# A change to a kernel

A Trainium2 kernel in Tile. Each change is traced through the code before it is run; then its result is given, and at the end why.

## The inputs

From the reference program:

~~~python
D_MODEL = 1024
BATCH = 1
SEQ = 1024
DEPTH = 2
CHUNK = 64
Q_BLOCK = 128
NORM_EPS = 1e-6
SB_HEADS = 8
SB_HEAD_DIM = 64
SB_WIDTH = SB_HEADS * SB_HEAD_DIM
POOL_WINDOWS = (2, 4, 8, 16)
POOL_GROUPS = len(POOL_WINDOWS)
POOL_WIDTH = D_MODEL - SB_WIDTH
POOL_GROUP_DIM = POOL_WIDTH // POOL_GROUPS
EVEN_IN_WIDTH = 3 * SB_WIDTH + POOL_WIDTH
EVEN_MIX_WIDTH = SB_WIDTH + POOL_WIDTH
GLA_HEADS = 4
GLA_KEY_WIDTH = D_MODEL // 2
GLA_VALUE_WIDTH = D_MODEL
GLA_KEY_DIM = GLA_KEY_WIDTH // GLA_HEADS
GLA_VALUE_DIM = GLA_VALUE_WIDTH // GLA_HEADS
GLA_GATE_RANK = 16
GLA_TAU = 16.0
ODD_IN_WIDTH = 2 * GLA_KEY_WIDTH + 2 * GLA_VALUE_WIDTH + GLA_GATE_RANK
FFN_HIDDEN = 2816
CONV_WIDTH = 3
N_EVEN = (DEPTH + 1) // 2
N_ODD = DEPTH // 2
kernel_name = "hybrid_stickbreak_pool_gla_convffn"
_drawn_inputs = setup_inputs
def setup_inputs(seed: int = 0) -> dict:
    key = jax.random.key(seed)
    ks = jax.random.split(key, 20)
    f32 = jnp.float32
    def nrm(k, shape, scale):
        return jax.random.normal(k, shape, f32) * scale
    return {
        "x": nrm(ks[0], (BATCH, SEQ, D_MODEL), 1.0),
        "mix_norm_even": 1.0 + nrm(ks[1], (N_EVEN, D_MODEL), 0.02),
        "w_in_even": nrm(ks[2], (N_EVEN, D_MODEL, EVEN_IN_WIDTH), D_MODEL ** -0.5),
        "sb_q_gain": 1.0 + nrm(ks[3], (N_EVEN, SB_HEAD_DIM), 0.02),
        "sb_k_gain": 1.0 + nrm(ks[4], (N_EVEN, SB_HEAD_DIM), 0.02),
        "pool_w": nrm(ks[5], (N_EVEN, POOL_GROUPS, POOL_GROUP_DIM, POOL_GROUP_DIM), POOL_GROUP_DIM ** -0.5),
        "pool_scale": 1.0 + nrm(ks[6], (N_EVEN, POOL_WIDTH), 0.1),
        "w_out_even": nrm(ks[7], (N_EVEN, EVEN_MIX_WIDTH, D_MODEL), EVEN_MIX_WIDTH ** -0.5),
        "mix_norm_odd": 1.0 + nrm(ks[8], (N_ODD, D_MODEL), 0.02),
        "w_in_odd": nrm(ks[9], (N_ODD, D_MODEL, ODD_IN_WIDTH), D_MODEL ** -0.5),
        "gla_w_a2": nrm(ks[10], (N_ODD, GLA_GATE_RANK, GLA_KEY_WIDTH), GLA_GATE_RANK ** -0.5),
        "gla_b_a": nrm(ks[11], (N_ODD, GLA_KEY_WIDTH), 0.01),
        "gla_o_gain": 1.0 + nrm(ks[12], (N_ODD, GLA_VALUE_DIM), 0.02),
        "w_out_odd": nrm(ks[13], (N_ODD, GLA_VALUE_WIDTH, D_MODEL), GLA_VALUE_WIDTH ** -0.5),
        "ffn_norm": 1.0 + nrm(ks[14], (DEPTH, D_MODEL), 0.02),
        "ffn_w_up": nrm(ks[15], (DEPTH, D_MODEL, 2 * FFN_HIDDEN), D_MODEL ** -0.5),
        "ffn_conv_w": nrm(ks[16], (DEPTH, CONV_WIDTH, 2 * FFN_HIDDEN), CONV_WIDTH ** -0.5),
        "ffn_conv_b": nrm(ks[17], (DEPTH, 2 * FFN_HIDDEN), 0.01),
        "ffn_w_down": nrm(ks[18], (DEPTH, FFN_HIDDEN, D_MODEL), FFN_HIDDEN ** -0.5),
    }
def setup_inputs(seed=0):
    import zlib
    import numpy as np
    out = dict(_drawn_inputs(seed))
    spreads = {}
    factors = {'mix_norm_even': 2.816,
     'sb_q_gain': 8.0,
     'sb_k_gain': 8.0,
     'mix_norm_odd': 3.473,
     'gla_b_a': 22.145,
     'gla_o_gain': 21.871,
     'ffn_norm': 2.878,
     'ffn_conv_b': 6.012}
    for name, (base, spread) in spreads.items():
        noise = np.random.default_rng([zlib.crc32(name.encode()), seed]).standard_normal(out[name].shape)
        drawn = base * np.exp(spread * noise) if base else spread * noise
        out[name] = __import__('jax').numpy.asarray(drawn.astype(out[name].dtype))
    for name, factor in factors.items():
        out[name] = (out[name] * factor).astype(out[name].dtype)
    return out
~~~

## The kernel

This version passes the check below. Parts that the changes do not touch are left out, as marked.

~~~python
import itertools
from contextlib import ExitStack
from types import SimpleNamespace
import numpy as np
import concourse.bass as bass
import concourse.tile as tile
from concourse import mybir
from concourse.masks import make_identity
from concourse._compat import with_exitstack
F32 = mybir.dt.float32
R32 = mybir.dt.float32r
AF = mybir.ActivationFunctionType
ALU = mybir.AluOpType
P = 128
T = 1024
D = 1024
KT = D // P
NT = T // P
EPS = 1e-6
MASK = 1e30
HEADS = 8
HD = 64
NPAIR = HEADS // 2
POOLG = 4
HALO = 16
GH = 4
GDK = 128
GDV = 256
RANK = 16
NCH = T // 64
TAU = 16.0
FH = 2816
FT = FH // P
FGROUP = 2
C_MIXE = 0
C_FFN0 = 8
C_MIXO = 16
C_FFN1 = 24
C_QG = 32
C_KG = 33
C_PS = 34
C_BA = 38
C_OG = 42
C_CONV = 44
NPAR = C_CONV + 2 * 4 * 2 * FT
# ... lines 46 to 68 left out
):
    nc = tc.nc
    V, S, G, PE = nc.vector, nc.scalar, nc.gpsimd, nc.tensor
    PSUM = bass.MemoryType.PSUM
    ctx.enter_context(tc.manual_schedule(engines={mybir.EngineType.PE}))
    const = ctx.enter_context(tc.tile_pool(name="const", bufs=1))
    wpool = ctx.enter_context(tc.tile_pool(name="wpool", bufs=2))
    hpool = ctx.enter_context(tc.tile_pool(name="hpool", bufs=16))
    small = ctx.enter_context(tc.tile_pool(name="small", bufs=2))
    xpool = ctx.enter_context(tc.tile_pool(name="xpool", bufs=11))
    psum = ctx.enter_context(tc.tile_pool(name="psum", bufs=1, space=PSUM))
    dram = ctx.enter_context(tc.tile_pool(name="dram", bufs=1, space=bass.MemoryType.DRAM))
    def slot(dtype, name):
        return xpool.tile([P, T], dtype, tag="x", name=name)
    turns = {}
    def share_out(**uses):
        turns.clear()
        turns.update({u: itertools.cycle(b) for u, b in uses.items()})
    def bank(tag):
        return psum.tile([P, 512], F32, tag=f"bank{next(turns[tag])}", name=tag)
    share_out(lin=(0, 1), z=(2, 3), t=(4, 5), d=(6, 7))
    HALVES = [slice(0, 512), slice(512, 1024)]
    ORDER = [0, 4, 1, 5, 2, 6, 3, 7]
    def load_split(src, pool=None, tags=("whi", "wlo", "wraw"), eng=None, nb=2, raw=None, parts=None,
                   fetched=None):
        srcs = src if isinstance(src, list) else [src]
        n = sum(a.free_size() for a in srcs)
        pool = pool or wpool
        if fetched is not None:
            raw = fetched
        elif raw is None:
            raw = (pool if len(tags) > 2 else wpool).tile([P, n], F32, tag=tags[2] if len(tags) > 2 else "wraw",
                                                      name="wraw", bufs=2 if "draw" in tags else 1)
        hi = pool.tile([P, n], R32, tag=tags[0], name="whi", bufs=nb)
        lo = pool.tile([P, n], R32, tag=tags[1], name="wlo", bufs=nb)
        def fetch(cs):
            if not isinstance(src, list):
                nc.sync.dma_start(raw[:, cs], src[:, cs])
                return
            c = 0
            for a in src:
                to = raw[:, c:c + a.free_size()]
                nc.sync.dma_start(to if len(a.shape) == 2 else to.rearrange("p (m k) -> p m k", k=a.shape[2]), a)
                c += a.free_size()
        def part(cs):
            if fetched is None:
                fetch(cs)
            S.copy(hi[:, cs], raw[:, cs])
            (eng or V).tensor_tensor(lo[:, cs], raw[:, cs], hi[:, cs].bitcast(F32), op=ALU.subtract)
        if parts is not None:
            parts.extend(lambda cs=cs: part(cs) for cs in HALVES)
        else:
            part(slice(0, n))
        return hi, lo
    def mm3(out, w, a, first, last):
        (wh, wl), (ah, al) = w, a
        n = len(out)
        for i in range(n):
            PE.matmul(out[i], wh, ah[i], start=first, stop=False)
        for i in range(n):
            PE.matmul(out[i], wh, al[i], start=False, stop=False)
        for i in range(n):
            PE.matmul(out[i], wl, ah[i], start=False, stop=last)
    def halves(t):
        return [t[:, cs] for cs in HALVES]
    def run(*gens):
        for g in gens:
            for _ in g:
                pass
    class Filler:
        def __init__(self):
            self.gens, self.debt = [], 0.0
        def add(self, *gens):
            self.gens += gens
# ... lines 143 to 176 left out
    def primed(gen, load):
        c = next(gen)
        load()
        yield c
        yield from gen
    def linear(src, h, evac, tag, ks=None, eng=None, late=None):
        w = load_split(src, eng=eng) if not isinstance(src, tuple) else src
        ks = ks or list(range(KT))
        ps = [bank(tag), bank(tag)]
        for n, k in enumerate(ks):
            sl = slice(k * P, (k + 1) * P)
            mm3(ps, (w[0][:, sl], w[1][:, sl]), (halves(h[k][0]), halves(h[k][1])),
                n == 0, n == len(ks) - 1)
            yield 1.3
        if late is not None:
            late.append(lambda: [evac(cs, p) for cs, p in zip(HALVES, ps)])
            return
        for cs, p in zip(HALVES, ps):
            evac(cs, p)
    def linear_h(src, h, evac, ks=None, eng=None, tag="lin"):
        w = load_split(src, eng=eng) if not isinstance(src, tuple) else src
        ks = ks or list(range(KT))
        for cs in HALVES:
            ps = bank(tag)
            for n, k in enumerate(ks):
                sl = slice(n * P, (n + 1) * P)
                mm3([ps], (w[0][:, sl], w[1][:, sl]), ([h[k][0][:, cs]], [h[k][1][:, cs]]),
                    n == 0, n == len(ks) - 1)
                yield 0.65
            evac(cs, ps)
    class Norm:
        def __init__(self, gain_col, acc_tile, sq_tile, add_eng=None):
            self.col, self.acc_tile, self.sq_tile = gain_col, acc_tile, sq_tile
            self.h, self.add_eng = [], add_eng
        def add(self, x, parts=None):
            k = len(self.h)
            hi = hpool.tile([P, T], R32, tag="h", name="h_hi")
            lo = hpool.tile([P, T], R32, tag="h", name="h_lo")
            g = pcol(self.col + k)
            for cs in parts or [slice(0, T)]:
                S.activation(hi[:, cs], x[:, cs], AF.Copy, scale=g)
                V.scalar_tensor_tensor(lo[:, cs], x[:, cs], g, hi[:, cs].bitcast(F32), op0=ALU.mult,
                                       op1=ALU.subtract)
            self.h.append((hi, lo))
            if k == 0:
                self.acc = self.acc_tile()
                S.activation(self.acc, x, AF.Square)
                return
            sq = self.sq_tile()
            S.activation(sq, x, AF.Square)
            (self.add_eng or (V if k == KT - 1 else G)).tensor_tensor(self.acc, self.acc, sq, op=ALU.add)
        def stats(self, tag):
            st = bank(tag)
            for j in range(NT):
                PE.matmul(st[:, 2 * j:2 * j + 2], self.acc[:, j * P:(j + 1) * P], ones[:, 0:2],
                          start=True, stop=True, skip_group_check=True)
            rt = small.tile([P, NT], F32, tag="rt", name="rt")
            S.activation(rt, st[:, 0:2 * NT].rearrange("p (j c) -> p j c", c=2)[:, :, 0],
                         AF.Sqrt, scale=1.0 / D, bias=epsc)
            V.reciprocal(rstd_tok, rt)
            self.dg = self.sq_tile()
            V.tensor_tensor(self.dg.rearrange("p (j m) -> p j m", m=P),
                            ident.unsqueeze(1).to_broadcast([P, NT, P]),
                            rstd_tok.unsqueeze(2).to_broadcast([P, NT, P]), op=ALU.mult)
        def spread(self, tags):
            for cs in HALVES:
                bc = bank(next(tags))
                PE.matmul(bc, ones, self.dg[:, cs], start=True, stop=True)
                S.copy(rstd_bc[:, cs], bc)
    class NormBlocks(Norm):
        def __init__(self, layer, gain_col, acc_tile, sq_tile):
            Norm.__init__(self, gain_col, acc_tile, sq_tile)
            self.layer, self.n = layer, 0
            self.b11, self.b12, self.b21, self.b22 = [], [], [], []
        def block(self, src, g=None):
            t = hpool.tile([P, T], R32, tag="h", name="blk")
            hi, lo = t[:, 0:512], t[:, 512:T]
            S.activation(hi, src, AF.Copy, scale=g)
            V.scalar_tensor_tensor(lo, src, g, hi.bitcast(F32), op0=ALU.mult, op1=ALU.subtract)
            return t
        def add(self, m, x):
            xs[m] = dram.tile([P, T], F32, tag=f"xs{self.layer}_{m}", name="xs")
            nc.sync.dma_start(xs[m], x)
            g = pcol(self.col + m)
            if m < KT // 2:
                self.b11.append(self.block(x[:, 0:512], g))
                self.b12.append(self.block(x[:, 512:T], g))
            else:
                self.b21.append(self.block(x[:, 0:512], g))
                self.b22.append(self.block(x[:, 512:T], g))
            self.n += 1
            sq = self.acc_tile() if self.n == 1 else self.sq_tile()
            S.activation(sq, x, AF.Square)
            if self.n == 1:
                self.part = sq
            elif self.n < KT - 1:
                G.dma_start(self.part, sq, accum_op=ALU.add)
            elif self.n == KT - 1:
                self.acc = sq
            else:
                V.tensor_tensor(self.acc, self.acc, sq, op=ALU.add)
                V.tensor_tensor(self.acc, self.acc, self.part, op=ALU.add)
            if m < KT // 2:
                S.activation(x, x, AF.Copy, scale=g)
    prm = const.tile([P, NPAR], F32, name="prm")
    nc.sync.dma_start(prm[:, 0:C_CONV], par[:, 0:C_CONV])
    cntc = const.tile([P, 4, 16], F32, name="cntc")
    ident = const.tile([P, P], F32, name="ident")
    make_identity(nc, ident)
    ones = const.tile([P, P], F32, name="ones")
    G.memset(ones, 1.0)
    epsc = const.tile([P, 1], F32, name="epsc")
    G.memset(epsc, EPS)
    ind2 = const.tile([P, 2], F32, name="ind2")
# ... lines 291 to 293 left out
    rstd_bc = const.tile([P, T], F32, name="rstd_bc")
    rstd_tok = const.tile([P, NT], F32, name="rstd_tok")
    nbig = const.tile([P, P], R32, name="nbig")
    later = const.tile([P, P], R32, name="later")
    def pcol(c):
        return prm[:, c:c + 1]
    ev = ExitStack()
    ep = ev.enter_context(tc.tile_pool(name="even", bufs=2, reuse_waits="tile"))
    def etile(tag, dtype=F32, n=T, bufs=2):
        return ep.tile([P, n], dtype, tag=tag, name=tag, bufs=bufs)
# ... lines 304 to 307 left out
    S.activation(nbig, ident, AF.Copy, scale=-MASK)
    norm = Norm(C_MIXE, lambda: slot(F32, "nacc"), lambda: etile("kl"), V)
# ... lines 310 to 353 left out
    loaded = {}
    def load(name, src, **kw):
        loaded[name] = load_split(src, **kw)
    def qk_prep(p, start=None, then=None):
        if start is not None:
            qg = slot(F32, "qg")
        else:
            pair = qd, kd = [[dram.tile([P, T], F32, tag=f"{n}{p}_{i}", name=n) for i in range(2)] for n in "qk"]
        sc = small.tile([P, 2, NT, 2], F32, tag="sc", name="sc")
        sqs = {}
        def square(i, cs, ps):
            sqs[i, cs.start] = sq = etile("sq", F32, 512, 2)
            S.activation(sq, ps, AF.Square)
        def stats(i):
            st = bank("t" if start is None else "d")
            for j in range(NT):
                sq = sqs[i, 512 * (j // 4)]
                PE.matmul(st[:, 2 * j:2 * j + 2], sq[:, (j % 4) * P:(j % 4 + 1) * P], ind2,
                          start=True, stop=True, skip_group_check=True)
            rb = rstd_tok.unsqueeze(2).to_broadcast([P, NT, 2])
            V.tensor_tensor(sc[:, i], st[:, 0:16].rearrange("p (j c) -> p j c", c=2), rb, op=ALU.mult)
            V.tensor_tensor(sc[:, i], sc[:, i], rb, op=ALU.mult)
        def q_evac(cs, ps):
            g = pcol(C_QG)
            if start is not None:
                S.activation(qg[:, cs], ps, AF.Copy, scale=g)
                square(0, cs, ps)
                return
            t = etile("hq", R32, T, 1)
            S.activation(t[:, 0:512], ps, AF.Copy, scale=g)
            V.scalar_tensor_tensor(t[:, 512:T], ps, g, t[:, 0:512].bitcast(F32), op0=ALU.mult, op1=ALU.subtract)
            square(0, cs, ps)
            for i in range(2):
                nc.sync.dma_start(qd[i][:, cs], t[:, HALVES[i]].bitcast(F32))
        kg = etile("kg", F32, T, 1)
        def k_evac(cs, ps):
            S.activation(kg[:, cs], ps, AF.Copy, scale=pcol(C_KG))
            square(1, cs, ps)
# ... lines 392 to 412 left out
        S.activation(sf, sf, AF.Sqrt, scale=1.0 / HD, bias=epsc)
        V.reciprocal(sf, sf)
        V.tensor_tensor(sc, sc, rstd_tok.unsqueeze(1).unsqueeze(3).to_broadcast([P, 2, NT, 2]), op=ALU.mult)
        qsc = small.tile([P, 2, NT * 2], F32, tag="qsc", name="qsc", bufs=3)
# ... lines 417 to 428 left out
        for i, cs in enumerate(HALVES):
# ... lines 430 to 457 left out
        for cs in parts:
# ... lines 459 to 496 left out
    def pool_out(g, late=False):
        ob = o_b[g]
        gh, gl = load_split(poolw[g], ep, ("gh", "gl"), nb=1, fetched=praw[g])
        if late:
            ph, pl = (hpool.tile([P, T], R32, tag="h", name=n) for n in ("ph", "pl"))
        else:
            ph, pl = (wpool.tile([P, T], R32, tag=t, name=n) for t, n in (("whi", "ph"), ("wlo", "pl")))
# ... lines 504 to 507 left out
        for cs in HALVES:
# ... lines 509 to 512 left out
        if not late:
            o_d[g] = dram.tile([P, T], F32, tag=f"ob{g}", name="ob")
# ... lines 515 to 517 left out
    first, last = [5, 6, 0, 1, 2, 7], [4, 3]
    def out_w(m):
        return [woe[m][:, P:6 * P], wol[0][:, m * P:(m + 1) * P]]
    def split_h(k):
        if k - NPAIR in o_d:
            return load_split(o_d[k - NPAIR], hpool, ("h", "h"), nb=16, eng=G)
        src = o_a[k] if k < NPAIR else o_b[k - NPAIR]
        mh = hpool.tile([P, T], R32, tag="h", name="mh")
        ml = hpool.tile([P, T], R32, tag="h", name="ml")
        S.copy(mh, src)
        V.tensor_sub(ml, src, mh.bitcast(F32))
        return mh, ml
# ... lines 530 to 563 left out
    def out_tile(m, w, both=False):
        x[m] = slot(F32, "x")
        nc.sync.dma_start(x[m], xT[m * P:(m + 1) * P, :])
        for css in [HALVES] if both else [[cs] for cs in HALVES]:
            pss = [bank("lin") for _ in css]
            for n, k in enumerate((0, 7, 6, 1, 2, 5)):
                sl = slice(first.index(k) * P, (first.index(k) + 1) * P)
                mm3(pss, (w[0][:, sl], w[1][:, sl]), [[t[:, cs] for cs in css] for t in mix[k]], n == 0, n == 5)
                yield 0.65 * len(css)
            for cs, ps in zip(css, pss):
                V.tensor_tensor(x[m][:, cs], x[m][:, cs], ps, op=ALU.add)
# ... lines 575 to 608 left out
        S.activation(z, z, AF.Sigmoid, scale=qsc[:, 0, col:col + 1])
    def weights(u):
        n, pt, z, first_ = u.n, u.pt, u.z, u.above is None
        if not first_:
            V.tensor_copy(pt[:, n:n + 1], u.above.pt[:, 0:1])
        pr = pt[:, 0:n][:, ::-1]
        V.tensor_tensor_scan(pr, pr, z[:, ::-1], 1.0 if first_ else u.above.pt[:, 0:1],
                             op0=ALU.mult, op1=ALU.bypass)
        u.bt = etile("bt", F32, 512, 2)
        V.tensor_tensor(u.bt[:, 0:n], z, pt[:, 1:n + 1], op=ALU.mult)
    def transpose(u):
# ... lines 620 to 623 left out
        at = u.grp["at"]
        if u.c not in at:
            at[u.c] = (ep.tile([P, 4, 256], R32, tag="ath", name="ath"),
                       ep.tile([P, 4, 256], R32, tag="atl", name="atl"))
# ... lines 628 to 632 left out
    def outputs(grp):
        p, a, g, at = grp["p"], grp["a"], grp["g"], grp["at"]
# ... lines 635 to 644 left out
        vl = small.tile([P, 256], F32, tag="ov", name="ov", bufs=1)
# ... lines 646 to 651 left out
        pss = [bank("lin"), bank("lin"), bank("t"), bank("t")]
# ... lines 653 to 658 left out
        for cs, ps in zip(HALVES, pss[0:2]):
            q_evac(cs, ps)
        for cs, ps in zip(HALVES, pss[2:4]):
# ... lines 662 to 674 left out
    share_out(lin=(0, 1), z=(2, 3, 6), t=(4, 5), d=(7,))
    def pool_pair(g, then):
        return [(pool_in(g, lambda: load(("x", g - 1), wxb[g - 1], eng=G)), 10.4), (pool_in(g - 1, then), 10.4)]
# ... lines 678 to 687 left out
    RATES = [0.915, 0.656, 0.822, 0.93, 0.975, 0.8, 0.743]
    F1, F2 = 0.442, 0.5
    FIX = 0
# ... lines 691 to 696 left out
    LAG = 2
    N = len(units)
    for s in range(-LAG, N):
# ... lines 700 to 728 left out
        fl.fill(rate * (1 - F1 - F2))
    w_last = load_split(out_w(KT - 1), ep, ("qs", "kh"))
    fl.drain()
    outputs(pend)
    mix[NPAIR - 1] = split_h(NPAIR - 1)
    run(out_tile(KT - 1, w_last))
    share_out(lin=(0, 1), z=(2, 3), t=(4, 5), d=(6, 7))
    xs = [None] * KT
    norm = NormBlocks(0, C_FFN0, lambda: slot(F32, "nacc"), lambda: slot(F32, "nsq"))
    ws = [load_split([woe[:, :, 0:P].rearrange("m p k -> p m k")]), load_split(wol[1])]
    ev.close()
    def add_tiles(ws, acts, tags, ms):
        n = len(ws)
        pss = {m: [bank(next(tags)), bank(next(tags))] for m in ms}
        for i, cs in enumerate(HALVES):
            for m in ms:
                sl = slice(m * P, (m + 1) * P)
                for k in range(n):
                    mm3([pss[m][i]], (ws[k][0][:, sl], ws[k][1][:, sl]),
                        ([acts[k][0][:, cs]], [acts[k][1][:, cs]]), k == 0, k == n - 1)
                V.tensor_tensor(x[m][:, cs], x[m][:, cs], pss[m][i], op=ALU.add)
    def accumulate(ws, acts, tags, after=None):
        for m in range(KT):
            add_tiles(ws, acts, tags, [m])
            if after is not None:
                after(m)
    def winograd(up, nm, wt, us, tm):
        T0, T1 = HALVES
        def ut(name, n=T, dtype=R32):
            return up.tile([P, n], dtype, name=name, tag=name)
        raw_g, s12, s34 = (ut(n, T, F32) for n in ("raw_g", "s12", "s34"))
        s12h, s12l, s34h, s34l, a22 = (ut(n) for n in ("s12h", "s12l", "s34h", "s34l", "a22"))
        A, raws = {}, {}
        def load_g(i):
            nc.sync.dma_start(raw_g, wt(i)[1])
        def load_a(i):
            raws[i] = wpool.tile([P, T], F32, tag="wraw", name="wraw", bufs=1)
            nc.sync.dma_start(raws[i], wt(i)[0])
        def load_s4(i):
            nc.sync.dma_start(s34[:, T1], wt(i)[0][:, T1])
        loads = (load_g, load_a, load_s4)
        def sums(i):
            V.tensor_tensor(s12[:, T0], raw_g[:, T0], raw_g[:, T1], op=ALU.add)
            V.tensor_tensor(s12[:, T1], raws[i][:, T0], s12[:, T0], op=ALU.subtract)
            G.dma_start(s34[:, T1], s12[:, T1], accum_op=ALU.add)
            V.tensor_tensor(s34[:, T0], raws[i][:, T0], raw_g[:, T0], op=ALU.subtract)
        def split_a11(i, to=None):
            A[i] = to or [wpool.tile([P, T], R32, tag=n, name=n) for n in ("whi", "wlo")]
            split(*A[i], raws[i])
        def split(hi, lo, src):
            S.copy(hi, src)
            V.tensor_sub(lo, src, hi.bitcast(F32))
        def split_s12():
            split(s12h, s12l, s12)
        def split_s34():
            split(s34h, s34l, s34)
        def split_a22():
            split(a22[:, T0], a22[:, T1], raw_g[:, T1])
        def prod(a, rt, ps, first=True):
            for k in range(4):
                sl = slice(k * P, (k + 1) * P)
                (wh, wl), (ah, al) = (a[0][:, sl], a[1][:, sl]), (rt[k][:, T0], rt[k][:, T1])
                for n, (w, m) in enumerate(((wh, ah), (wh, al), (wl, ah))):
                    PE.matmul(ps, w, m, start=first and k == 0 and n == 0, stop=k == 3 and n == 2,
                              skip_group_check=True)
        ngain = small.tile([P, 4], F32, tag="ngain", name="ngain", bufs=1)
        S.activation(ngain, prm[:, nm.col + 4:nm.col + 8], AF.Copy, scale=-1.0)
        rhs = {n: [None] * 4 for n in ("T1", "T2", "T3", "T4")}
        def rblock(n, k):
            if n == "T4" and k < 3:
                t = slot(R32, "T4")
            elif n == "T1":
                t = hpool.tile([P, T], R32, tag="h", name="blk")
            else:
                t = ut(f"{n}_{k}")
            src = {"T1": x[k][:, T0], "T3": x[k][:, T1], "T2": x[k + 4][:, T1], "T4": x[k + 4][:, T0]}[n]
            split(t[:, T0], t[:, T1], src)
            rhs[n][k] = t
        def rsums(k):
            lo_, hi_, g, ng = x[k], x[k + 4], pcol(nm.col + k + 4), ngain[:, k:k + 1]
            V.tensor_tensor(lo_[:, T0], lo_[:, T1], lo_[:, T0], op=ALU.subtract)
            V.scalar_tensor_tensor(lo_[:, T1], hi_[:, T1], g, lo_[:, T1], op0=ALU.mult, op1=ALU.subtract)
            V.scalar_tensor_tensor(hi_[:, T1], hi_[:, T1], ng, lo_[:, T0], op0=ALU.mult, op1=ALU.add)
            V.scalar_tensor_tensor(hi_[:, T0], hi_[:, T0], g, hi_[:, T1], op0=ALU.mult, op1=ALU.add)
        def scaled(dst, cs):
            V.tensor_tensor(dst, dst, rstd_bc[:, cs], op=ALU.mult)
        class Pair:
            def __init__(self, i):
                self.i = i
                tmp, self.ua, self.ug = tm[i % 2], us[2 * i % 3], us[(2 * i + 1) % 3]
                self.p1, self.u2, self.u3 = tmp[:, T0], tmp[:, T1], tmp[:, T0]
                self.A, self.B, self.C, self.D = (bank(t) for t in ("lin", "z", "t", "d"))
            def P1(self):
                self.ah, self.al = A.pop(self.i)
                prod((self.ah, self.al), nm.b11, self.A)
                S.copy(self.p1, self.A)
            def P5(self):
                prod((s12h[:, T0], s12l[:, T0]), rhs["T1"], self.B)
            def P6(self):
                prod((s12h[:, T1], s12l[:, T1]), rhs["T2"], self.A, False)
                S.copy(self.u2, self.A)
            def P2(self):
                prod((self.ah[:, T1], self.al[:, T1]), nm.b21, self.C)
                V.tensor_tensor(self.ua[:, T0], self.p1, self.C, op=ALU.add)
            def P7(self):
                prod((s34h[:, T0], s34l[:, T0]), rhs["T3"], self.A, False)
                S.copy(self.u3, self.A)
                V.tensor_tensor(self.ug[:, T1], self.u3, self.B, op=ALU.add)
            def P4(self):
                prod((a22[:, T0], a22[:, T1]), rhs["T4"], self.D)
            def D21(self):
                V.tensor_tensor(self.ug[:, T0], self.u3, self.D, op=ALU.add)
            def P3(self):
                prod((s34h[:, T1], s34l[:, T1]), nm.b22, self.B, False)
                V.tensor_tensor(self.ua[:, T1], self.u2, self.B, op=ALU.add)
        return SimpleNamespace(**{n: v for n, v in locals().items() if n in WNAMES.split()})
    WNAMES = 'load_g load_a load_s4 sums split split_a11 split_a22 split_s12 split_s34 rblock rsums scaled Pair raw_g s12 s34 s12h s12l s34h s34l'
    def ffn(layer, nm, after, ow, mixt, onward=None):
        ev = ExitStack()
        up = ev.enter_context(tc.tile_pool(name=f"up{layer}", bufs=1, reuse_waits="tile"))
        T0, T1 = HALVES
        def raw_a(i):
            raw = wpool.tile([P, T], F32, tag="wraw", name="wraw", bufs=1)
            nc.sync.dma_start(raw, wup[layer, i])
            hi = wpool.tile([P, T], R32, tag="whi", name="whi")
            lo = wpool.tile([P, T], R32, tag="wlo", name="wlo")
            S.copy(hi, raw)
            V.tensor_sub(lo, raw, hi.bitcast(F32))
            return raw, hi, lo
        us, tm = [], []
        w = winograd(up, nm, lambda i: (wup[layer, i], wup[layer, FT + i]), us, tm)
        sums, split, split_a11, split_a22 = w.sums, w.split, w.split_a11, w.split_a22
        split_s12, split_s34, load_g, load_a, load_s4 = w.split_s12, w.split_s34, w.load_g, w.load_a, w.load_s4
        rblock, rsums, scaled, Pair = w.rblock, w.rsums, w.scaled, w.Pair
        s12, s34, s12h, s12l, s34h, s34l = w.s12, w.s34, w.s12h, w.s12l, w.s34h, w.s34l
        loads = (load_g, load_a, load_s4)
        def conv(m, u, c):
            b = C_CONV + (layer * 2 * FT + m) * 4
            S.activation(c, u, AF.Identity, scale=pcol(b + 2), bias=pcol(b + 3))
            V.scalar_tensor_tensor(c[:, 1:], u[:, :T - 1], pcol(b + 1), c[:, 1:],
                                   op0=ALU.mult, op1=ALU.add)
            V.scalar_tensor_tensor(c[:, 2:], u[:, :T - 2], pcol(b), c[:, 2:],
                                   op0=ALU.mult, op1=ALU.add)
        AHEAD = 3
        first = []
        for i, hl, raw, tag in ((0, (s12h, s12l), s12, "lin"), (FT, (s34h, s34l), s34, "z")):
            nc.sync.dma_start(raw, wup[layer, i])
            split(*hl, raw)
            first.append((hl, [bank(tag), bank(tag)]))
        def plain_tile(w, ps, n):
            k = ORDER[n]
            rt = (nm.b11[k], nm.b12[k]) if k < 4 else (nm.b21[k - 4], nm.b22[k - 4])
            sl = slice(k * P, (k + 1) * P)
            mm3(ps, (w[0][:, sl], w[1][:, sl]), ([t[:, T0] for t in rt], [t[:, T1] for t in rt]),
                n == 0, n == KT - 1)
        def first_tile(n):
            for w, ps in first:
                plain_tile(w, ps, n)
        def plain(i, tags, amid=None):
            w, ps = raw_a(i)[1:], [bank(t) for t in tags]
            for n in range(KT):
                plain_tile(w, ps, n)
                if n == 4 and amid is not None:
                    amid()
            return ps
        otags = itertools.cycle("td")
        add_tiles(ow, mixt, otags, ORDER[:AHEAD])
        for n, m in enumerate(ORDER):
            if n >= AHEAD:
                add_tiles(ow, mixt, otags, [m])
            nm.add(m, x[m])
            if n >= AHEAD:
                first_tile(n - AHEAD)
        for k in range(4):
            rsums(k)
            for n in ("T4", "T2", "T3"):
                rblock(n, k)
        for n in range(KT - AHEAD, KT):
            first_tile(n)
        nm.stats("t")
        ps = plain(1, "td", lambda: nm.spread(iter("dt")))
        def evacuate(ps):
            us.append(slot(F32, "u"))
            for cs, b in zip(HALVES, ps):
                V.tensor_tensor(us[-1][:, cs], b, rstd_bc[:, cs], op=ALU.mult)
        for b in [b for _, b in first] + [ps]:
            evacuate(b)
        ps = plain(FT + 1, ("lin", "z"))
        for k in range(4):
            rblock("T1", k)
        for ld in loads:
            ld(2)
        split_a22()
        sums(2)
        split_a11(2)
        split_s12()
        split_s34()
        tm += [slot(F32, "tm") for _ in range(2)]
        cs_ = [slot(F32, "c") for _ in range(3)]
        acts = []
        down = []
        def first_down():
            for f, raw in ((0, s12), (1, s34)):
                w = load_split(wdn[layer, f])
                nc.sync.dma_start(raw, acts[f])
                t = [hpool.tile([P, T], R32, tag="h", name="act") for g in ("ahi", "alo")]
                S.copy(t[0], raw)
                V.tensor_sub(t[1], raw, t[0].bitcast(F32))
                down.append((w, t))
        for i in range(FT):
            nx = i + 1 < FT
# ... lines 940 to 946 left out
            else:
                further = i + 2 < FT
                if i == 2:
                    p = Pair(i)
                    p.P1()
                ua, ug = p.ua, p.ug
# ... lines 953 to 991 left out
            act = dram.tile([P, T], F32, tag=f"act{layer}_{i}", name="act")
# ... lines 993 to 997 left out
        ev.close()
        ev = ExitStack()
        dn = ev.enter_context(tc.tile_pool(name=f"dn{layer}", bufs=2, reuse_waits="tile"))
        tags = itertools.cycle(("lin", "z", "t", "d"))
        f = 0
        for gi, n in enumerate(DGROUPS):
            last = gi == len(DGROUPS) - 1
            ws, hl = [], []
            for _ in range(n):
                if gi == 0:
                    w, t = down[f]
                else:
                    w = load_split(wdn[layer, f], dn, ("dhi", "dlo", "draw"), nb=6)
                    a32 = dn.tile([P, T], F32, tag="a32", name="a32")
                    nc.sync.dma_start(a32, acts[f])
                    if last:
                        t = [wpool.tile([P, T], R32, tag=g, name="act") for g in ("whi", "wlo")]
                    else:
                        t = [hpool.tile([P, T], R32, tag="h", name="act") for g in ("ahi", "alo")]
                    S.copy(t[0], a32)
                    G.tensor_tensor(t[1], a32, t[0].bitcast(F32), op=ALU.subtract)
                ws.append(w)
                hl.append(t)
                f += 1
            if last and onward is not None:
                then = onward(lambda src: load_split(src, dn, ("dhi", "dlo", "draw"), nb=6))
                accumulate(ws, hl, itertools.cycle(("z", "t", "d")),
                           lambda m: (after(m), next(then) if m >= 3 else None))
                for c in range(2):
                    raw = dn.tile([P, wov0.shape[2]], F32, tag="draw", name="draw", bufs=2)
                    ahead.append(load_split(wov0[c], raw=raw))
                run(then)
            else:
                accumulate(ws, hl, tags, after if last else None)
        ev.close()
    DGROUPS = [2, 3, 3, 3, 3, 3, 3, 2]
    n0 = norm
    norm = Norm(C_MIXO, lambda: slot(F32, "nacc"), lambda: slot(F32, "nsq"), V)
    n0.sq_tile = lambda: slot(F32, "ndg")
    late = []
    ahead = []
    k32s = {}
    def onward(load):
        return linear(load(wok[0]), norm.h, lambda cs, ps: V.tensor_tensor(
            k32s[0][:, cs], ps, rstd_bc[:, cs], op=ALU.mult), "lin",
            late=late)
    norm.sq_tile = lambda: slot(F32, "nsq")
    ffn(0, n0, lambda m: norm.add(x[m], HALVES if m == KT - 1 else None), ws, [mix[k] for k in last], onward)
    ev = ExitStack()
    op = ev.enter_context(tc.tile_pool(name="odd", bufs=1, reuse_waits="tile"))
    h = norm.h
    def t32(name, shape=(P, T)):
        return op.tile(list(shape), F32, tag="t32", name=name, bufs=3)
    alow = op.tile([P, T], R32, name="alow")
    w2s = op.tile([P, GH * GDK], R32, name="w2s")
    gate, qhl, vhl, sr = {}, {}, {}, {}
    atok = small.tile([P, NT, RANK], F32, tag="atok", name="atok", bufs=1)
    def k_proj(hd, **kw):
        k32 = k32s[hd] = t32("k32")
        yield from linear(wok[hd], h, lambda cs, ps: V.tensor_tensor(
            k32[:, cs], ps, rstd_bc[:, cs], op=ALU.mult), "lin", **kw)
    def q_proj(hd):
        q32 = t32("q32")
        yield from linear(woq[hd], h, lambda cs, ps: V.scalar_tensor_tensor(
            q32[:, cs], ps, GDK ** -0.5, rstd_bc[:, cs], op0=ALU.mult, op1=ALU.mult), "z")
        qh = op.tile([P, T], R32, tag="qh", name="qh")
        ql = op.tile([P, T], R32, tag="ql", name="ql")
        S.copy(qh, q32)
        V.tensor_sub(ql, q32, qh.bitcast(F32))
        qhl[hd] = (qh, ql)
    def r_proj(hd, f):
        r32 = slot(F32, "r32")
        yield from linear(wor[2 * hd + f], h, lambda cs, ps: V.tensor_tensor(
            r32[:, cs], ps, rstd_bc[:, cs], op=ALU.mult), ("lin", "z")[f])
        S.activation(r32, r32, AF.Silu)
        sr[hd, f] = r32
    def r_proj_h(hd, f):
        r32 = sr[hd, f] = slot(F32, "r32")
        def evac(cs, ps):
            V.tensor_tensor(r32[:, cs], ps, rstd_bc[:, cs], op=ALU.mult)
            S.activation(r32[:, cs], r32[:, cs], AF.Silu)
        yield from linear_h(wor[2 * hd + f], h, evac, tag="z")
    def v_proj(hd, wt=None):
        n = GDV + (RANK if hd == 0 else 0)
        wt = wt or [load_split(wov[hd - 1][c]) for c in range(2)]
        vh = [op.tile([P, 4, GDV], R32, tag="vm", name="vh", bufs=4) for _ in range(2)]
        vl = [op.tile([P, 4, GDV], R32, tag="vm", name="vl", bufs=4) for _ in range(2)]
        vhl[hd] = (vh, vl)
        for j in range(NT):
            ps = bank("td"[j % 2] if hd == 0 else "tz"[j % 2])
            ts_ = slice(j * P, (j + 1) * P)
            for k in range(KT):
                wh, wl = wt[k // 4]
                sl = slice((k % 4) * n, (k % 4 + 1) * n)
                PE.matmul(ps[:, 0:n], h[k][0][:, ts_], wh[:, sl], start=k == 0, stop=False)
                PE.matmul(ps[:, 0:n], h[k][0][:, ts_], wl[:, sl], start=False, stop=False)
                PE.matmul(ps[:, 0:n], h[k][1][:, ts_], wh[:, sl], start=False, stop=k == KT - 1)
            yield 2.6
            rs = rstd_tok[:, j:j + 1]
            dh, dl = vh[j // 4][:, j % 4], vl[j // 4][:, j % 4]
            S.activation(dh, ps[:, 0:GDV], AF.Copy, scale=rs)
            V.scalar_tensor_tensor(dl, ps[:, 0:GDV], rs, dh.bitcast(F32), op0=ALU.mult, op1=ALU.subtract)
            if hd == 0:
                S.activation(atok[:, j], ps[:, GDV:n], AF.Copy, scale=rs)
# ... lines 1102 to 1113 left out
        for jh, cs in enumerate(HALVES):
# ... lines 1115 to 1120 left out
    def gates(hd):
        ba = pcol(C_BA + hd)
        l1, l2 = t32("l1"), t32("l2")
        for i, cs in enumerate(HALVES):
            gp = bank("lin")
            PE.matmul(gp, w2s[:, hd * GDK:(hd + 1) * GDK], alow[:, cs], start=True, stop=True)
            S.activation(l1[:, cs], gp, AF.Abs, bias=ba)
            V.tensor_scalar(l2[:, cs], gp, ba, 0.0, op0=ALU.add, op1=ALU.min)
        S.activation(l1, l1, AF.Sigmoid)
        S.activation(l1, l1, AF.Ln)
        yield
        lv = l1.rearrange("p (c t) -> p c t", t=64)
        mv = l2.rearrange("p (c t) -> p c t", t=64)
        dec = small.tile([P, NCH], F32, tag="dec", name="dec")
        V.tensor_tensor(dec, lv[:, :, 0], mv[:, :, 0], op=ALU.add)
        V.tensor_tensor(lv[:, :, 0:63], lv[:, :, 1:64], mv[:, :, 1:64], op=ALU.add)
        G.memset(lv[:, :, 63:64], 0.0)
        for c in range(NCH):
            rev = lv[:, c, ::-1]
            V.tensor_tensor_scan(rev, ones[:, 0:64], rev, 0.0, op0=ALU.mult, op1=ALU.add)
        V.tensor_tensor(dec, dec, lv[:, :, 0], op=ALU.add)
        S.activation(l1, l1, AF.Exp, scale=1.0 / TAU)
        S.activation(dec, dec, AF.Exp, scale=1.0 / TAU)
        gate[hd] = (l1, dec)
    def keys(hd):
        k32, (e, _) = k32s[hd], gate[hd]
        V.tensor_tensor(k32, k32, e, op=ALU.mult)
        kdh = op.tile([P, NT, GDK], R32, tag="kdh", name="kdh")
        kdl = op.tile([P, NT, GDK], R32, tag="kdl", name="kdl")
        for jh in range(2):
            tp = bank("td"[jh])
            for jj in range(4):
                j = 4 * jh + jj
                PE.transpose(tp[:, jj * P:(jj + 1) * P], k32[:, j * P:(j + 1) * P], ident)
            dh = kdh[:, 4 * jh:4 * jh + 4].rearrange("p j d -> p (j d)")
            dl = kdl[:, 4 * jh:4 * jh + 4].rearrange("p j d -> p (j d)")
            S.copy(dh, tp)
            V.tensor_sub(dl, tp, dh.bitcast(F32))
        return kdh, kdl
    def recur(hd, kd, fl, us):
# ... lines 1161 to 1163 left out
        ss = small.tile([P, NT], F32, tag="ss", name="ss")
        st_prev = None
        todo = None
        def read(j, sh, sl_):
            po = bank("t")
            ts_ = slice(j * P, (j + 1) * P)
            shf, slf = sh.rearrange("p a d -> p (a d)"), sl_.rearrange("p a d -> p (a d)")
            PE.matmul(po, qh[:, ts_], shf, start=True, stop=False)
            PE.matmul(po, ql[:, ts_], shf, start=False, stop=False)
            PE.matmul(po, qh[:, ts_], slf, start=False, stop=True)
            oj = oraw[j // 4][:, j % 4]
            S.copy(oj[0:64], po[0:64, 0:GDV])
            S.copy(oj[64:128], po[64:128, GDV:512])
            jk = small.tile([P, GDV], F32, tag="ov", name="junk", bufs=1)
            S.activation(jk, oj, AF.Square, accum_out=ss[:, j:j + 1])
        for j in range(NT):
            sh = op.tile([P, 2, GDV], R32, tag="sh", name="sh", bufs=2)
            sl_ = op.tile([P, 2, GDV], R32, tag="sl", name="sl", bufs=2)
            for half in range(2):
# ... lines 1183 to 1189 left out
                st = op.tile([P, GDV], F32, tag="state", name="state", bufs=2)
# ... lines 1191 to 1205 left out
    def gated(hd, oraw, ss, pool=None, tag="vm", nb=4):
        S.activation(ss, ss, AF.Sqrt, scale=1.0 / GDV, bias=epsc)
        V.reciprocal(ss, ss)
        for j in range(NT):
            oj = oraw[j // 4][:, j % 4]
            if j < NT // 2:
                S.activation(oj, oj, AF.Copy, scale=ss[:, j:j + 1])
            else:
                G.tensor_scalar(oj, oj, ss[:, j:j + 1], 0.0, op0=ALU.mult, op1=ALU.add)
        mixt = []
        for f in range(2):
            mixt.append([(pool or op).tile([P, T], R32, tag=tag, name=n, bufs=nb) for n in ("mh", "ml")])
        for jh, cs in enumerate(HALVES):
            yield mixt
            tps = [bank("t"), bank("d")]
            for jj in range(4):
                for f in range(2):
                    PE.transpose(tps[f][:, jj * P:(jj + 1) * P], oraw[jh][:, jj, f * P:(f + 1) * P], ident)
            for f in range(2):
                r = sr[hd, f]
                V.scalar_tensor_tensor(r[:, cs], tps[f], pcol(C_OG + f), r[:, cs],
                                       op0=ALU.mult, op1=ALU.mult)
                S.copy(mixt[f][0][:, cs], r[:, cs])
                V.tensor_sub(mixt[f][1][:, cs], r[:, cs], mixt[f][0][:, cs].bitcast(F32))
    def out_weights(hd):
        return [load_split(woo[2 * hd]), load_split(woo[2 * hd + 1], op, ("dhi", "dlo"), nb=1)]
    k32s[0] = t32("k32")
# ... lines 1233 to 1244 left out
    for _ in range(3):
        next(q)
    run(g)
    for _ in range(3):
        next(q)
    run(gates(0))
    run(q, r_proj(0, 0))
    rr = r_proj(0, 1)
    for _ in range(4):
# ... lines 1254 to 1257 left out
    for hd in range(GH):
# ... lines 1259 to 1261 left out
        if hd < GH - 1:
            q = q_proj(hd + 1)
            if hd:
                run(r_proj(hd, 1), k_proj(hd + 1))
            else:
                for _ in range(4):
                    next(q)
            g = gated(hd, oraw, ss)
            mixt = next(g)
            run(g)
            gt = gates(hd + 1)
            next(gt)
            run(q)
            accumulate(out_weights(hd), mixt, itertools.cycle(("t", "d", "lin", "z")),
                       lambda m: run(gt) if m == 2 else None)
            kd = keys(hd + 1)
            run(v_proj(hd + 1))
        else:
            r = r_proj_h(hd, 1)
            for _ in range(KT + 1):
                next(r)
            g = gated(hd, oraw, ss, hpool, "h", 16)
            mixt = next(g)
            next(g)
            run(r, g)
            ow = [load_split(woo[2 * hd]), load_split(woo[2 * hd + 1])]
    ev.close()
    nnorm = NormBlocks(1, C_FFN1, lambda: slot(F32, "nacc"), lambda: slot(F32, "nsq"))
    ffn(1, nnorm, lambda m: [nc.sync.dma_start(yT[m * P:(m + 1) * P, cs], x[m][:, cs]) for cs in HALVES],
        ow, mixt)
def _tiles(w):
    k, m = w.shape
    return np.ascontiguousarray(
        w.reshape(k // P, P, m // P, P).transpose(2, 1, 0, 3).reshape(m // P, P, k))
def _vtiles(w):
    k, m = w.shape
    return np.ascontiguousarray(
        w.reshape(2, 4, P, m // 256, 256).transpose(3, 0, 2, 1, 4).reshape(m // 256, 2, P, 1024))
def _cols(v):
    return v.reshape(-1, P).T
def kernel(**inputs):
    import concourse.bacc as _bacc
# ... lines 1304 to 1309 left out
    par = np.concatenate(
        [
            _cols(a["mix_norm_even"][0]), _cols(a["ffn_norm"][0]),
            _cols(a["mix_norm_odd"][0]), _cols(a["ffn_norm"][1]),
            np.tile(a["sb_q_gain"][0], 2)[:, None], np.tile(a["sb_k_gain"][0], 2)[:, None],
# ... lines 1315 to 1328 left out
        "wov0": v0, "wov": _vtiles(wio[:, 1280:2048]), "wor": _tiles(wio[:, 2048:3072]),
# ... lines 1330 to 1336 left out
    args = [nc.dram_tensor(k, v.shape, _mybir.dt.from_np(v.dtype), kind="ExternalInput").ap()
            for k, v in arrays.items()]
    out = nc.dram_tensor("out_yT", (D, T), _mybir.dt.from_np(np.dtype("float32")), kind="ExternalOutput").ap()
# ... lines 1340 to 1344 left out
~~~

## The check

Each version is built for the chip and then run in the instruction-level simulator with its race detector on. The run must end, and the outputs must be finite and agree with the reference within bounds. A version can fail by a data race, a semaphore race, a deadlock, NaN or inf, wrong values, a read of memory that it has not written, or a refusal by the build. The simulator fills memory that was never written with NaN and refuses most reads of bytes that still belong to an earlier tile. Tile gives a tile its slot at its first write; tiles of one tag take their slots in the order in which the code first writes them, while other ready work may be reordered; a deadlock over slots is found when the kernel is built.

## Change 1, to the kernel above

~~~diff
--- before.py
+++ after.py
@@ -214,9 +214,10 @@
             lo = hpool.tile([P, T], R32, tag="h", name="h_lo")
             g = pcol(self.col + k)
             for cs in parts or [slice(0, T)]:
-                S.activation(hi[:, cs], x[:, cs], AF.Copy, scale=g)
-                V.scalar_tensor_tensor(lo[:, cs], x[:, cs], g, hi[:, cs].bitcast(F32), op0=ALU.mult,
-                                       op1=ALU.subtract)
+                a = S.activation(hi[:, cs], x[:, cs], AF.Copy, scale=g)
+                b = V.scalar_tensor_tensor(lo[:, cs], x[:, cs], g, hi[:, cs].bitcast(F32), op0=ALU.mult,
+                                           op1=ALU.subtract)
+            self.last = a.ins, b.ins
             self.h.append((hi, lo))
             if k == 0:
                 self.acc = self.acc_tile()
@@ -225,6 +226,11 @@
             sq = self.sq_tile()
             S.activation(sq, x, AF.Square)
             (self.add_eng or (V if k == KT - 1 else G)).tensor_tensor(self.acc, self.acc, sq, op=ALU.add)
+        def behind(self):
+            st = ExitStack()
+            for ins in self.last:
+                st.enter_context(tc.issue_after(ins))
+            return st
         def stats(self, tag):
             st = bank(tag)
             for j in range(NT):
@@ -251,8 +257,9 @@
         def block(self, src, g=None):
             t = hpool.tile([P, T], R32, tag="h", name="blk")
             hi, lo = t[:, 0:512], t[:, 512:T]
-            S.activation(hi, src, AF.Copy, scale=g)
-            V.scalar_tensor_tensor(lo, src, g, hi.bitcast(F32), op0=ALU.mult, op1=ALU.subtract)
+            a = S.activation(hi, src, AF.Copy, scale=g)
+            b = V.scalar_tensor_tensor(lo, src, g, hi.bitcast(F32), op0=ALU.mult, op1=ALU.subtract)
+            self.last = a.ins, b.ins
             return t
         def add(self, m, x):
             xs[m] = dram.tile([P, T], F32, tag=f"xs{self.layer}_{m}", name="xs")
@@ -737,6 +744,7 @@
     norm = NormBlocks(0, C_FFN0, lambda: slot(F32, "nacc"), lambda: slot(F32, "nsq"))
     ws = [load_split([woe[:, :, 0:P].rearrange("m p k -> p m k")]), load_split(wol[1])]
     ev.close()
+    added = {}
     def add_tiles(ws, acts, tags, ms):
         n = len(ws)
         pss = {m: [bank(next(tags)), bank(next(tags))] for m in ms}
@@ -746,7 +754,7 @@
                 for k in range(n):
                     mm3([pss[m][i]], (ws[k][0][:, sl], ws[k][1][:, sl]),
                         ([acts[k][0][:, cs]], [acts[k][1][:, cs]]), k == 0, k == n - 1)
-                V.tensor_tensor(x[m][:, cs], x[m][:, cs], pss[m][i], op=ALU.add)
+                added[m] = V.tensor_tensor(x[m][:, cs], x[m][:, cs], pss[m][i], op=ALU.add).ins
     def accumulate(ws, acts, tags, after=None):
         for m in range(KT):
             add_tiles(ws, acts, tags, [m])
@@ -842,7 +850,7 @@
                 prod((s34h[:, T1], s34l[:, T1]), nm.b22, self.B, False)
                 V.tensor_tensor(self.ua[:, T1], self.u2, self.B, op=ALU.add)
         return SimpleNamespace(**{n: v for n, v in locals().items() if n in WNAMES.split()})
-    WNAMES = 'load_g load_a load_s4 sums split split_a11 split_a22 split_s12 split_s34 rblock rsums scaled Pair raw_g s12 s34 s12h s12l s34h s34l'
+    WNAMES = 'load_g load_a load_s4 sums split split_a11 split_a22 split_s12 split_s34 rblock rsums scaled Pair raw_g s12 s34 s12h s12l s34h s34l a22'
     def ffn(layer, nm, after, ow, mixt, onward=None):
         ev = ExitStack()
         up = ev.enter_context(tc.tile_pool(name=f"up{layer}", bufs=1, reuse_waits="tile"))
@@ -918,11 +926,12 @@
             rblock("T1", k)
         for ld in loads:
             ld(2)
-        split_a22()
-        sums(2)
-        split_a11(2)
-        split_s12()
-        split_s34()
+        with nm.behind():
+            split_a22()
+            sums(2)
+            split_a11(2)
+            split_s12()
+            split_s34()
         tm += [slot(F32, "tm") for _ in range(2)]
         cs_ = [slot(F32, "c") for _ in range(3)]
         acts = []
@@ -1023,9 +1032,10 @@
                 then = onward(lambda src: load_split(src, dn, ("dhi", "dlo", "draw"), nb=6))
                 accumulate(ws, hl, itertools.cycle(("z", "t", "d")),
                            lambda m: (after(m), next(then) if m >= 3 else None))
-                for c in range(2):
-                    raw = dn.tile([P, wov0.shape[2]], F32, tag="draw", name="draw", bufs=2)
-                    ahead.append(load_split(wov0[c], raw=raw))
+                with norm.behind():
+                    for c in range(2):
+                        raw = dn.tile([P, wov0.shape[2]], F32, tag="draw", name="draw", bufs=2)
+                        ahead.append(load_split(wov0[c], raw=raw))
                 run(then)
             else:
                 accumulate(ws, hl, tags, after if last else None)
@@ -1057,7 +1067,7 @@
         yield from linear(wok[hd], h, lambda cs, ps: V.tensor_tensor(
             k32[:, cs], ps, rstd_bc[:, cs], op=ALU.mult), "lin", **kw)
     def q_proj(hd):
-        q32 = t32("q32")
+        q32 = slot(F32, "q32")
         yield from linear(woq[hd], h, lambda cs, ps: V.scalar_tensor_tensor(
             q32[:, cs], ps, GDK ** -0.5, rstd_bc[:, cs], op0=ALU.mult, op1=ALU.mult), "z")
         qh = op.tile([P, T], R32, tag="qh", name="qh")
@@ -1269,11 +1279,15 @@
             g = gated(hd, oraw, ss)
             mixt = next(g)
             run(g)
+            ow = out_weights(hd)
             gt = gates(hd + 1)
             next(gt)
             run(q)
-            accumulate(out_weights(hd), mixt, itertools.cycle(("t", "d", "lin", "z")),
-                       lambda m: run(gt) if m == 2 else None)
+            def scans(m):
+                if m == 2:
+                    with tc.issue_after(added[m]):
+                        run(gt)
+            accumulate(ow, mixt, itertools.cycle(("t", "d", "lin", "z")), scans)
             kd = keys(hd + 1)
             run(v_proj(hd + 1))
         else:
~~~

### Trace

1. Hunks in order.
- `Norm.add`, `NormBlocks.block`: keep the `hi` Copy (ScalarE) and `lo` op (VectorE) as `self.last`.
- `behind()`: two `tc.issue_after` contexts.
- `add_tiles`: `added[m]` keeps the residual add; `WNAMES` gains `a22`.
- `ffn`: splits and `sums(2)` run under `nm.behind()`.
- Last down group: the `wov0` loads run under `norm.behind()`; tags `draw`, `whi`, `wlo`.
- `q_proj`: `q32` moves from `t32` (bufs 3) to `x` (bufs 11).
- Head loop: `out_weights(hd)` moves ahead of `gates(hd + 1)` and `run(q)`; tags `whi`, `wlo` (bufs 2), `wraw` (bufs 1), `dhi`, `dlo` (bufs 1). `run(gt)` queues behind `added[2]`.

2. Bookkeeping hunks. `a22` is a local of `winograd`, so the namespace picks it up and no instruction changes. `added` is defined before every call of `add_tiles`. In `Norm.add` with `parts=HALVES`, `a`, `b` are the second half's pair. No operand or engine changes.

3. `nm.behind()` in `ffn`. `self.last` comes from the last `block` of `nm.add(7, x[7])`, since `ORDER` ends in 7; `rblock` calls `split`, not `block`. Both targets are traced before the block. `issue_after` adds an edge only on the target's engine, so `G.dma_start` in `sums` gets none. Can a target depend on the block? `block` writes an `h` tile from `x[7]`. The block writes `a22`, `s12`, `s34`, their split tiles and `whi`/`wlo`. It frees no `h` slot, and `x[7]` is summed by matmuls and residual adds traced earlier. The edges run along trace order.

4. `norm.behind()`. `norm` is the odd-layer `Norm`; `accumulate` has run `after(7)`, so `self.last` is the second half of `x[7]`. The two `load_split(wov0[c], raw=raw)` take `whi`/`wlo`, held by the last group's two `t` pairs. Their last readers are the matmuls of `add_tiles` for m = 7, which come before `norm.add(x[7])`. The new edge only repeats that order.

5. `issue_after(added[m])` at m = 2. `accumulate` calls `add_tiles(..., [2])` and then `after(2)`, so `added[2]` is the fresh second-half add. The rest of `gates` reads `l1`, `l2`, `ones`. `added[2]` needs `mixt`, `ow` and banks, none produced by the scans. No cycle from this edge.

6. The hoisted `out_weights`: count `whi` tiles. `q = q_proj(hd + 1)` is a generator; its `load_split` runs at the first `next`. `linear` yields once per k, 8 times.
- hd = 0: four `next(q)` load `woq[1]` as tile W(a) and trace k = 0..3. `out_weights(0)` takes W(a+1) for `woo[0]`; `woo[1]` goes to `dhi`/`dlo`. `run(q)` reads W(a) for k = 4..7, `accumulate` reads W(a+1). Two live, bufs 2.
- hd = 1: `run(r_proj(1, 1), k_proj(2))` use two tiles and trace all their readers. `out_weights(1)` takes W(b) for `woo[2]`. `run(q)` now loads `woq[2]` as W(b+1), in the slot of `k_proj`'s weights. `accumulate` reads W(b). Two live.
- hd = 2: the same with `woo[4]`, `woq[3]`. hd = 3 takes the unchanged `else`.
Does W(b+1) wait on anything after `run(q)`? Its slot is freed by `k_proj` matmuls, earlier in the PE order fixed by `manual_schedule`. W(b) takes the slot freed by `r_proj` matmuls. After `accumulate`, `v_proj` takes two tiles, freed by the q matmuls and by `accumulate`, both traced before the `v_proj` matmuls. `wlo` follows the same sequence.

7. `wraw`, bufs 1. With two tags, `load_split(woo[2 * hd + 1], op, ("dhi", "dlo"), nb=1)` takes raw from `wpool` tag `wraw`. Order at hd = 1: `woo[2]`, `woo[3]`, `woq[2]`. So `woq[2]`'s fetch needs `S.copy` into `dhi` and the subtract into `dlo`. Those slots were held by head 0's `ow[1]`, last read by head 0's `accumulate`, long traced. At hd = 0, whether lines 1233-1244 or 1254-1261 hold `dhi` or `whi` is left out; the only printed use of `dhi` in `op` is `out_weights`. The chain ends on earlier matmuls.

8. `q32` in tag `x`, 11 slots. `x[0..7]` hold 8, leaving 3 for `r32` and `q32`. `q32` is first written at the evac after k = 7 and last read by `V.tensor_sub(ql, ...)` at the end of `q_proj`.
- Prologue: `run(q, r_proj(0, 0))` writes `q32`, splits it, then `sr[0,0]` (9), `rr` gives `sr[0,1]` (10). With `q32` unreleased, 11. `nacc` and `nsq` of the norm may still be live early, but their readers are the `stats` and `spread` matmuls; `q32`'s evac reads `rstd_bc`, which `spread` writes, so both are done by then.
- hd = 0: `run(g)` traces the last reads of `sr[0,0]`, `sr[0,1]` (`V.tensor_sub(mixt[f][1]...)`) before `run(q)` writes `q32`. At most 8 + 2 + 1 = 11.
- hd = 1, 2: where `sr[hd, 0]` and possibly `sr[hd+1, 0]` are written is left out (`recur`, 1259-1261). With both `sr[hd,*]` and one further `r32`, 11 are held, and `q32` waits for `gated`'s reads, traced earlier and independent of q.
Could a later `r32` wait on `q32`? `q32` frees once `qh`, `ql` (bufs 1) are written; their previous readers are `read` matmuls of `recur(hd)`, traced earlier. Shape `[P, T]` F32 equals the slot size, so no pool grows. Both halves are written by the evacs before `S.copy(qh, q32)`.

9. First-write order in tag `x`. For hd ≥ 1 the tile() call and the writes both occur inside `run(q)`. For hd = 0 the call is at the first `next(q)` and the write at `run(q)`; `gated`, `out_weights` and `gates` take no `x` tile between. In the prologue, lines 1233-1244 are left out; slots are given at first write, so an early call reserves nothing.

10. `t32`, bufs 3, now without `q32`. At `next(gt)`: `k32[hd+1]`, `l1`, `l2` make 3. Before, `q32` was a fourth in flight; now the sequence is shorter. `l1` and `l2` take slots of head hd's tiles, whose readers are already traced. Pressure drops.

11. Banks. `out_weights` uses none; the `lin` pair of `gates`, the `z` pair of q and the `accumulate` cycle keep their order. At hd = 0, q holds banks 2, 3 open across `gated` (`t`, `d`) and `gates` (`lin`), unchanged by the diff.

12. Weighing. All new edges point back along trace order, and data hazards stay tracked by Tile. No arithmetic changes. The riskiest places are `q32` in tag `x`, at 11 of 11, closed by `run(g)` freeing `sr[hd, *]` before `run(q)`; and `ow` held across `run(q)`, at 2 of 2 `whi` slots, closed by `woo[2 * hd + 1]` going to `("dhi", "dlo")`. A residual slot deadlock could come from lines left out. The forecast is a pass.

Verdict before the run: it passes the check (chance of passing: 80 in 100).

### Result

The version passed the check. It also gave the right result on a Trainium2 chip.

## Why change 1 passed

A near version deadlocked:

~~~text
DeadlockException: Deadlock detected!
Tile q32_9952 (needed by I-10067, InstTensorScalarPtr from kernel.py::1071) is waiting for a slot of tag 't32' of pool 'odd' (bufs=3); all of that tag's slots are held by k32_9747, l1_10031, l2_10032.
Tile z_10102 (needed by I-10110, InstMatmult from kernel.py::127) is waiting for a slot of tag 'bank2' of pool 'psum' (bufs=1); all of that tag's slots are held by z_9959.
Tile wraw_10507 (needed by I-10510, InstDMACopy from kernel.py::106) is waiting for a slot of tag 'wraw' (without tag= or offset=, a tile's tag is its name) of pool 'wpool' (bufs=1); all of that tag's slots are held by wraw_10259.
[cut]
~~~

From that version to this one:

~~~diff
--- before.py
+++ after.py
@@ -1068,5 +1068,5 @@
             k32[:, cs], ps, rstd_bc[:, cs], op=ALU.mult), "lin", **kw)
     def q_proj(hd):
-        q32 = t32("q32")
+        q32 = slot(F32, "q32")
         yield from linear(woq[hd], h, lambda cs, ps: V.scalar_tensor_tensor(
             q32[:, cs], ps, GDK ** -0.5, rstd_bc[:, cs], op0=ALU.mult, op1=ALU.mult), "z")
@@ -1280,8 +1280,8 @@
             mixt = next(g)
             run(g)
+            ow = out_weights(hd)
             gt = gates(hd + 1)
             next(gt)
             run(q)
-            ow = out_weights(hd)
             def scans(m):
                 if m == 2:
~~~

The deciding line is `q32 = slot(F32, "q32")`. The rule, from the code and the message: a tag has `bufs` slots, and a slot returns only after its tile's last access, write or read. `t32` has `bufs=3`; after `next(gt)`, `k32`, `l1` and `l2` hold all three.

In the near version `q32 = t32("q32")` is a fourth. The message names this: `q32_9952` waits for `t32`, held by `k32_9747`, `l1_10031`, `l2_10032`. `l2` frees after the rest of `gates`, `l1` and `k32` after `keys`. `tc.issue_after(added[m])` queues the rest of `gates` behind the m = 2 add. That add needs `accumulate` matmuls, and the m = 1 pair (cycle `t, d, lin, z`) takes bank 2, which `z_9959`, likely q's PSUM tile, holds until its evacuation into `q32`. `z_10102` waits there and the cycle closes.

The original kernel also had `t32("q32")`, but no edge tied the rest of `gates` to the add, so VectorE could run its adds that read `l2` first and free `l2`. In tag `x`, by the printed lines of the head loop, `q32` waits at most on `sr[hd, *]`, whose readers in `run(g)` depend on neither `q32` nor the scans. The `wraw` wait is likely downstream; `q32` in `x` with `out_weights` left late: not run.

The trace in hindsight. Steps 8 and 10 decided it: `q32` fits tag `x` (8 + 2 + 1 = 11) and `t32` holds three. Step 10 counted `q32` as the fourth tile but concluded only "Pressure drops", and step 5's "No cycle from this edge" never tested `added[2]`'s banks against `q32`'s slot; it holds only because `q32` left `t32`. Step 12 therefore ranked other risks first. Step 9's "`gated`, `out_weights` and `gates` take no `x` tile between" holds: their tiles come from `op`, `wpool`, `small` and the banks. Step 4 is false in "The new edge only repeats that order": the `wov0` splits needed only the m = 7 matmuls for their slots, and the edge queues them also behind the Copy and the `lo` op of `norm.add(x[7])`. That is harmless, since neither of those two waits on the `wov0` tiles. Steps 7, 8 and 9 rested on left-out lines; the pass settles that no slot deadlock hides there.

To carry over. When an `issue_after` edge delays the readers that free a full tag, list every tile waiting on that tag and check whether the edge's target depends on it through PSUM banks or PE order.
